# A change to a kernel

A Trainium2 kernel in raw Bass. Each change is traced through the code before it is run; then its result is given, and at the end why.

## The inputs

From the reference program:

~~~python
D_MODEL = 1024
BATCH = 1
SEQ = 2048
DEPTH = 1
N_MIXERS = 4
N_HEADS = 16
HEAD_DIM = D_MODEL // N_HEADS
D_FF = ((8 * D_MODEL // 3 + 127) // 128) * 128
SHORT_CONV_K = 3
CONFORMER_K = 31
FFN_CONV_K = 3
FOX_Q_BLOCK = 128
MOBA_BLOCK = 256
MOBA_TOPK = 3
MOBA_Q_CHUNK = 64
ALIBI_MAX_EXP = 8.0
RMS_EPS = 1e-6
LN_EPS = 1e-5
NEG_INF = -1e30
kernel_name = 'hybrid_interleaved_conv_fox_moba_block'
_drawn_inputs = setup_inputs
def setup_inputs(seed: int = 0) -> dict:
    key = jax.random.key(seed)
    ks = iter(jax.random.split(key, 40))
    f32 = jnp.float32
    D = D_MODEL
    def w(shape, fan_in, mult=1.0):
        return jax.random.normal(next(ks), shape, f32) * (mult * fan_in ** -0.5)
    def gain(shape):
        return 1.0 + 0.02 * jax.random.normal(next(ks), shape, f32)
    def bias(shape):
        return 0.02 * jax.random.normal(next(ks), shape, f32)
    n_a, n_b, n_c, n_d = [len(range(m, DEPTH, N_MIXERS)) for m in range(N_MIXERS)]
    return {
        'x': jax.random.normal(next(ks), (BATCH, SEQ, D), f32),
        'c': jax.random.normal(next(ks), (BATCH, D), f32),
        'ln_mix_g': gain((DEPTH, D)),
        'ln_ffn_g': gain((DEPTH, D)),
        'ada_w': w((DEPTH, D, 6 * D), D, 0.5),
        'ada_b': bias((DEPTH, 6 * D)),
        'ffn_up': w((DEPTH, D, 2 * D_FF), D),
        'ffn_conv': w((DEPTH, FFN_CONV_K, D_FF), FFN_CONV_K),
        'ffn_down': w((DEPTH, D_FF, D), D_FF),
        'sc_in': w((n_a, D, 3 * D), D),
        'sc_conv': w((n_a, SHORT_CONV_K, D), SHORT_CONV_K),
        'sc_out': w((n_a, D, D), D),
        'cf_in': w((n_b, D, 2 * D), D),
        'cf_dw': w((n_b, CONFORMER_K, D), CONFORMER_K),
        'cf_dw_b': bias((n_b, D)),
        'cf_ln_g': gain((n_b, D)),
        'cf_ln_b': bias((n_b, D)),
        'cf_out': w((n_b, D, D), D),
        'fox_in': w((n_c, D, 3 * D + N_HEADS), D),
        'fox_bf': jax.random.uniform(next(ks), (n_c, N_HEADS), f32, 1.0, 4.0),
        'fox_qn': gain((n_c, HEAD_DIM)),
        'fox_kn': gain((n_c, HEAD_DIM)),
        'fox_out': w((n_c, D, D), D),
        'moba_in': w((n_d, D, 3 * D), D),
        'moba_qn': gain((n_d, HEAD_DIM)),
        'moba_kn': gain((n_d, HEAD_DIM)),
        'moba_out': w((n_d, D, D), D),
    }
def setup_inputs(seed=0):
    import zlib
    import numpy as np
    out = dict(_drawn_inputs(seed))
    spreads = {}
    factors = {'ln_mix_g': 4.511, 'ln_ffn_g': 39.138}
    for name, (base, spread) in spreads.items():
        noise = np.random.default_rng([zlib.crc32(name.encode()), seed]).standard_normal(out[name].shape)
        drawn = base * np.exp(spread * noise) if base else spread * noise
        out[name] = jnp.asarray(drawn.astype(out[name].dtype))
    for name, factor in factors.items():
        out[name] = (out[name] * factor).astype(out[name].dtype)
    return out
~~~

## The kernel

This version passes the check below. Parts that the changes do not touch are left out, as marked.

~~~python
from contextlib import ExitStack
import concourse.bass as bass
from concourse import mybir
F32 = mybir.dt.float32
F32R = mybir.dt.float32r
BF16 = mybir.dt.bfloat16
ALU = mybir.AluOpType
ACT = mybir.ActivationFunctionType
P = 128
RMS_EPS = 1e-6
HALVES = 2
BLOCK = 512
KIB = 1024
def decoder_layer(nc, x, c, ln_mix_g, ln_ffn_g, ada_w, ada_b, ffn_up, ffn_conv, ffn_down,
                  sc_in, sc_conv, sc_out, out):
    _, SEQ, D = x.shape
    F = ffn_down.shape[1]
    SPAN = SEQ // HALVES
    NK = D // P
    NF = F // P
    NB = SPAN // BLOCK
    NT = SPAN // P
    TB = BLOCK // P
# ... lines 24 to 30 left out
    UNITS = UB + UC + UP + UE + 2
# ... lines 32 to 48 left out
    ada_v = ada_w[0].rearrange("(k p) n -> k p n", p=P)
    with ExitStack() as ctx:
        arena_base = (nc.sbuf_base + 63) // 64 * 64
        arena_bytes = 204 * KIB
        ctx.enter_context(nc.sbuf_tensor("arena", [P, (arena_bytes + 64) // 4], F32))
        at = [arena_base]
# ... lines 55 to 61 left out
        h_hi = place("h_hi", [P, NB, NK, BLOCK], F32R, region(32 * KIB))
        h_lo_at = region(32 * KIB)
        h_lo = place("h_lo", [P, NB, NK, BLOCK], F32R, h_lo_at)
# ... lines 65 to 69 left out
        Y_at = region(32 * KIB)
# ... lines 71 to 77 left out
        gated = place("gated", [P, 2, BLOCK], F32, YS_at + 2 * (SPAN + 8) * 4)
        m_at = x1_at + 32 * KIB - (SPAN + 8) * 4
        m = place("m", [P, SPAN + 8], F32, m_at)
        ada_sum = place("ada_sum", [P, 2 * D], F32, x1_at + 16 * KIB)
        stage_y = place("stage_y", [P, TB, D], F32, Y_at + 16 * KIB)
# ... lines 83 to 89 stand in the diff
        square_out = place("square_out", [P, D], BF16, scratch_at)
        tmp = place("tmp", [P, BLOCK], F32, scratch_at + 2 * KIB)
        ident = place("ident", [P, P], F32, region(512))
        ones = place("ones", [P, P], F32, region(512))
        vec_rows = place("vec_rows", [P, 2, P], F32, region(1024))
        V_ADA, V_C = 0, 6 * NK
        V_GM, V_GF = V_C + NK, V_C + 2 * NK
        V_SC = V_GF + NK
        ROWS0 = V_SC + TAPS * NK
        V_FC, ROWS1 = ROWS0, TAPS * NF
        cols = place("cols", [P, ROWS0 + ROWS1], F32, region(4 * (ROWS0 + ROWS1)))
        cond = place("cond", [P, NK], F32, region(32))
        scale_c = place("scale_c", [P, 2, NK], F32, region(64))
        shift_c = place("shift_c", [P, 2, NK], F32, region(64))
        mod_tmp = place("mod_tmp", [P, NK], F32, region(32))
# ... lines 105 to 108 left out
        m_halo = place("m_halo", [P, NK, 2], F32, region(NK * 8))
        u_halo = place("u_halo", [P, NF, 2], F32, region(NF * 8))
        ps = ctx.enter_context(nc.psum_tensor("ps", [P, 8, BLOCK], F32))
        def sem(name):
            return ctx.enter_context(nc.semaphore(name))
# ... lines 114 to 119 stand in the diff
        raw_loaded = [sem(f"raw_loaded{i}") for i in range(2)]
        w_hi_made, w_ready, w_used, gate_folded = sem("w_hi_made"), sem("w_ready"), sem("w_used"), sem("gate_folded")
        load_turns, split_turns = sem("load_turns"), sem("split_turns")
        x_staged = [sem(f"x_staged{i}") for i in range(NT)]
        squared, rstd_made, rstd_step = sem("squared"), sem("rstd_made"), sem("rstd_step")
# ... lines 125 to 130 stand in the diff
        mixer_done, mixer_scaled, x1_made = sem("mixer_done"), sem("mixer_scaled"), sem("x1_made")
        x1_loaded = [sem(f"x1_loaded{i}") for i in range(NB)]
        up_done, u_tapped, ffn_conv_step = sem("up_done"), sem("u_tapped"), sem("ffn_conv_step")
        convolved, silu_made, gated_made = sem("convolved"), sem("silu_made"), sem("gated_made")
# ... lines 135 to 153 stand in the diff
        block = ctx.enter_context(nc.Block())
        @block.sync
# ... lines 156 to 166 stand in the diff
                    sp.wait_ge(w_ready, n - 1)
                    sp.sem_inc(load_turns, 1)
                sp.dma_start(raw[:, r, :] if len(src.shape) == 2 else
                             raw[:, r, :].rearrange("p (a b) -> p a b", a=src.shape[1]),
                             src).then_inc(raw_loaded[r], 16)
            def sc_in_stripe(chunk, j):
                return sc_in_v[:, :, bass.ds(((j + 1) % 3) * D + chunk * P, P)]
            def up_stripe(chunk, j):
                return up_v[:, :, bass.ds(j * F + chunk * P, P)]
            def load_x(h, t):
                if h > 0 and t == 0:
                    sp.wait_ge(up_done, 2 * ITEMS * h)
                if h > 0 and t == TB:
                    sp.wait_ge(down_done, DOWNS * (GROUPS * h - 1))
                sp.dma_start(stage_of(0, t), x_t[NT * h + t]).then_inc(x_staged[t], 16)
# ... lines 182 to 188 left out
            for h in range(HALVES):
                U = UNITS * h
                if h == 0:
                    rows(vec_rows[V_ADA:V_C, 0, :], ada_b[0])
                    rows(vec_rows[V_C:V_GM, 0, :], c[0])
                    rows(vec_rows[V_GM:V_GF, 0, :], ln_mix_g[0])
# ... lines 195 to 208 stand in the diff
                    load_ada(1, range(4, 8))
                    load_raw(1, sc_in_stripe(1, 2), 5)
                    for j in range(6, 9):
                        load_raw(j % 2, sc_in_stripe(j // 3, j % 3), j)
                    load_ada(2, range(4))
# ... lines 214 to 221 left out
                if h == 0:
                    sp.wait_ge(mod_made, len(VECTORS))
                else:
                    sp.wait_ge(out_stored, 16 * NT * h)
                load_residual(h, 0)
                for i in range(UC):
                    dh, s = divmod(i, NK // 2)
                    load_raw(i % 2, sc_out_v[:, 2 * s:2 * s + 2, dh * BLOCK:(dh + 1) * BLOCK], U + C0 + i)
                    if i == 4:
                        sp.wait_ge(y_made, NK * NB * (h + 1))
# ... lines 232 to 251 left out
                for t in range(NT):
                    sp.wait_ge(down_added, DOWNS * (GROUPS * (h + 1) - 1) + 2 * t + 2 + 4)
                    sp.dma_start(out_t[NT * h + t], x1[:, t, :]).then_inc(out_stored, 16)
            sp.wait_ge(out_stored, 16 * NT * HALVES)
        @block.gpsimd
        def _(pool):
# ... lines 258 to 265 left out
            def split(n, n2, slot, used, gate=None):
                r, m = n2
                pool.wait_ge(raw_loaded[r], 16 * (m + 1))
                if used is not None:
                    pool.wait_ge(w_used, used)
                if gate is not None:
                    pool.tensor_tensor(raw[:, r, :], raw[:, r, :], gate_row[:, 1, :], ALU.mult).then_inc(gate_folded, 1)
                    pool.wait_ge(gate_folded, gate)
                pool.sem_inc(split_turns, 1)
                pool.tensor_scalar(w_hi[:, slot, :], raw[:, r, :], 1.0, 1.0, ALU.mult, ALU.mult).then_inc(w_hi_made, 1)
                pool.wait_ge(w_hi_made, n + 1)
                pool.tensor_tensor(w_lo[:, slot, :], raw[:, r, :], w_hi[:, slot, :].bitcast(F32),
                                   ALU.subtract).then_inc(w_ready, 1)
            def take_rstd(h, stage, t):
                i = tile_index(h, stage, t)
                pool.wait_ge(squared, i + 1)
                pool.tensor_scalar(mean_sq[:, i:i + 1], sumsq[:, i:i + 1], 1.0 / D, RMS_EPS,
# ... lines 283 to 297 stand in the diff
                split(U + i + extra, (i % 2, (U + i) // 2 + extra_raw), slot_of(i), used, gate)
            for h in range(HALVES):
                U = UNITS * h
# ... lines 301 to 317 stand in the diff
                        split_at(U, i, 6 * pair, 3 * pair)
                for i in range(C0, P0):
                    split_at(U, i)
                take_rstd(h, 1, 0)
# ... lines 322 to 337 left out
                if h == 0:
                    pool.wait_ge(mod_made, len(VECTORS))
# ... lines 340 to 348 left out
        def _(act):
            def square(h, stage, t):
                i = tile_index(h, stage, t)
                if stage == 0:
                    act.wait_ge(x_staged[t], 16 * (h + 1))
                    src = stage_of(stage, t)
                else:
                    act.wait_ge(x1_made, 2 * NT * h + NT + t + 1)
                    src = x1[:, t, :]
                if i > 0:
                    act.wait_ge(squared, i)
                act.activation(square_out[:], src, ACT.Square, accum_out=sumsq[:, i:i + 1]).then_inc(squared, 1)
            def norm(h, stage, t):
                i = tile_index(h, stage, t)
# ... lines 363 to 381 stand in the diff
                    act.activation(y[:, bass.ds(chunk, 1), b * BLOCK:(b + 1) * BLOCK],
                                   m[:, 2 + b * BLOCK:2 + (b + 1) * BLOCK].unsqueeze(1), ACT.Copy,
                                   scale=cols[:, bass.ds(V_SC + 2 * NK + chunk, 1)]).then_inc(m_tapped, 1)
            def make_y_hi(h, n):
                dh, grp, s = n // 8, n // 4 % 2, n % 4
                if n < 2:
                    act.wait_ge(y_made, NB * (NK * h + NK - 1))
                elif n == 3:
                    act.wait_ge(y_made, NB * NK * (h + 1) - 1)
                elif n == 4:
                    act.wait_ge(y_made, NB * NK * (h + 1))
# ... lines 393 to 396 left out
            def ffn_item(h, q, qe, chunk, chunk_e, b, par, j):
# ... lines 398 to 404 left out
                if b == NB - 1 and h + 1 < HALVES:
                    act.activation(u_halo[:, bass.ds(ce, 1), :].rearrange("p a b -> p (a b)"),
                                   ps[:, u_bank, BLOCK - 2:BLOCK], ACT.Copy)
                act.activation(gated[:, pp, :], ps[:, u_bank, :], ACT.Copy,
                               scale=cols[:, bass.ds(V_FC + 2 * NF + ce, 1)]).then_inc(u_tapped, 1)
                act.wait_ge(convolved, Q + 1)
# ... lines 411 to 416 stand in the diff
            act.wait_ge(cols_made, 1)
            act.activation(cond[:], cols[:, V_C:V_GM], ACT.Silu).then_inc(cond_made, 1)
            def norm_block(h, stage, t0):
                square(h, stage, t0)
                for t in range(t0 + 1, t0 + TB):
                    square(h, stage, t)
# ... lines 423 to 436 stand in the diff
                square(h, 1, 0)
                square(h, 1, 1)
                norm(h, 1, 0)
                make_y_hi(h, 14)
# ... lines 441 to 461 left out
                if h + 1 < HALVES:
# ... lines 463 to 467 left out
                        norm(h + 1, 0, TB + t - 1)
                        square(h + 1, 0, TB + t)
                    norm(h + 1, 0, NT - 1)
                    for t in range(TB, NT):
# ... lines 472 to 489 stand in the diff
                dve.wait_ge(mod_reduced, v + 1)
                if kind == "gate":
                    dve.wait_ge(gate_bias_loaded, 32)
                    dve.tensor_tensor(gate_row[:, which, 0:BLOCK], ps[:, sum_bank(v), :], gate_row[:, which, 0:BLOCK], ALU.add)
                    dve.tensor_tensor(gate_row[:, which, BLOCK:D], ps[:, sum_bank(v) + 1, :], gate_row[:, which, BLOCK:D],
                                      ALU.add).then_inc(mod_made, 1)
# ... lines 496 to 522 stand in the diff
                def yb(b):
                    return y[:, bass.ds(chunk, 1), b * BLOCK:(b + 1) * BLOCK].rearrange("p a n -> p (a n)")
                halo = m_halo[:, bass.ds(chunk, 1), :].rearrange("p a n -> p (a n)")
# ... lines 526 to 532 stand in the diff
                    dve.wait_ge(m_tapped, N + NB * chunk + b + 1)
                    dve.scalar_tensor_tensor(out=yb(b), in0=m[:, 1 + b * BLOCK:1 + (b + 1) * BLOCK], scalar=tap(1),
                                             in1=yb(b), op0=ALU.mult, op1=ALU.add).then_inc(conv_step, 1)
                if h + 1 < HALVES:
                    dve.tensor_copy(halo, m[:, SPAN:SPAN + 2])
                for b in range(NB):
                    dve.wait_ge(conv_step, 2 * N + 2 * NB * chunk + b + 1)
                    dve.scalar_tensor_tensor(out=yb(b), in0=m[:, b * BLOCK:(b + 1) * BLOCK], scalar=tap(0),
                                             in1=yb(b), op0=ALU.mult, op1=ALU.add).then_inc(conv_step, 1)
                if last:
                    make_y_lo(h, 0)
# ... lines 544 to 550 stand in the diff
                dve.wait_ge(y_hi_made, 16 * h + n + 1)
                dve.tensor_tensor(y_lo[:, n % 2], y[:, 2 * s:2 * s + 2, grp * BLOCK:(grp + 1) * BLOCK],
                                  y_hi[:, n % 2].bitcast(F32), ALU.subtract).then_inc(y_split, 1)
            def residual(h, group):
                dh, grp = divmod(group, 2)
                cut = slice(dh * BLOCK, (dh + 1) * BLOCK)
                if h == 0 and group == 0:
                    dve.wait_ge(mod_made, len(VECTORS))
                if dh == 0:
                    dve.wait_ge(x1_loaded[grp], 16 * (h + 1))
                for i in range(TB):
# ... lines 562 to 566 left out
                    dve.tensor_tensor(tmp[:], ps[:, 4 + i, :], gate_row[:, 0, cut], ALU.mult).then_inc(mixer_scaled, 1)
                    dve.wait_ge(mixer_scaled, n + 1)
                    dve.tensor_tensor(x1[:, t, cut], tmp[:], x1[:, t, cut], ALU.add).then_inc(x1_made, 1)
            def ffn_item(h, q, qe, chunk, chunk_e, b, par, j):
# ... lines 571 to 577 left out
                dve.scalar_tensor_tensor(out=g, in0=us[:, j, 1 + b * BLOCK:1 + (b + 1) * BLOCK], scalar=tap(1),
                                         in1=g, op0=ALU.mult, op1=ALU.add).then_inc(ffn_conv_step, 1)
                dve.wait_ge(ffn_conv_step, Q + 1)
                dve.scalar_tensor_tensor(out=g, in0=us[:, j, b * BLOCK:(b + 1) * BLOCK], scalar=tap(0),
                                         in1=g, op0=ALU.mult, op1=ALU.add).then_inc(convolved, 1)
                dve.wait_ge(silu_made, Q + 1)
                dve.wait_ge(up_done, 2 * Q + 2)
                dve.tensor_tensor(g, ps[:, 2 * pp + 1, :], g, ALU.mult).then_inc(gated_made, 1)
                dve.wait_ge(mid_hi_made, Q + 1)
                cut = slice(b * BLOCK, (b + 1) * BLOCK)
                dve.tensor_tensor(mid_lo[par][:, j, cut], g, mid_hi[par][:, j, cut].bitcast(F32),
                                  ALU.subtract).then_inc(mid_ready, 1)
            def add_down(h, g, ge, next_a=False):
                N = DOWNS * (GROUPS * h + g + ge)
                for r in range(DOWNS):
                    t, dh = divmod(r, 2)
                    cut = slice(dh * BLOCK, (dh + 1) * BLOCK)
                    dve.wait_ge(down_done, N + r + 1)
                    dve.tensor_tensor(x1[:, t, cut], ps[:, 4 + r % 4, :], x1[:, t, cut], ALU.add).then_inc(down_added, 1)
                    if next_a and dh == 1 and t in NEXT_A:
                        modulate(h + 1, 0, NEXT_A.index(t))
            dve.sem_inc(down_added, 4)
            dve.wait_ge(const_made, 1)
# ... lines 601 to 609 stand in the diff
            for h in range(HALVES):
                if h == 0:
# ... lines 612 to 618 stand in the diff
                    with dve.Fori(4, NK - 1) as chunk:
                        stage_b(h, chunk)
                else:
                    dve.wait_ge(out_stored, 16 * NT * h)
                    with dve.Fori(0, NK - 1) as chunk:
# ... lines 624 to 650 left out
        def _(pe):
            def products(bank, pairs, start=True, stop=True, gone=(), first_done=None):
                last = len(pairs) - 1
                gone = list(gone)
                for i, ((s_hi, s_lo), (v_hi, v_lo)) in enumerate(pairs):
                    a = pe.matmul(ps[:, bank, :], s_hi, v_hi, start=start and i == 0, stop=False)
                    b = pe.matmul(ps[:, bank, :], s_hi, v_lo, start=False, stop=False)
                    op = pe.matmul(ps[:, bank, :], s_lo, v_hi, start=False, stop=stop and i == last)
                    if i == 0:
                        for done, signal in zip((a, b), gone):
                            done.then_inc(signal, 1)
# ... lines 662 to 690 stand in the diff
                    for i in range(2):
                        op = pe.matmul(ps[:, sum_bank(v) + i, :], ones[:], part[:, i * BLOCK:(i + 1) * BLOCK],
                                       start=True, stop=True)
                else:
                    for k in range(NK):
# ... lines 696 to 701 stand in the diff
                for j in range(3):
                    pe.wait_ge(w_ready, UNITS * h + 3 * chunk + j + 1)
# ... lines 704 to 714 stand in the diff
                slot = slot_of(C0 + 4 * dh + s)
                gone = [y_used] if n > 0 else [w_used]
                if n > 0 and (n - 1) // 4 % 2 == 1:
                    gone.append(w_used)
                if grp == 0:
                    pe.wait_ge(w_ready, UNITS * h + C0 + 4 * dh + s + 1)
                pe.wait_ge(y_split, 16 * h + n + 1)
                for i in range(TB):
                    if s == 0 and n > 0:
                        pe.wait_ge(x1_made, 16 * h + n - TB + i + 1)
                    cut = slice(i * P, (i + 1) * P)
# ... lines 726 to 731 left out
            def up_part(h, q, qe, i, ie, j, b, gone):
                if j == 0 and q >= 2:
                    pe.wait_ge(gated_made, ITEMS * h + q + qe - 1)
                if b == 0:
                    pe.wait_ge(w_ready, UNITS * h + i + ie + 1)
                project(slot_of(i), b, 2 * (q % 2) + j, (w_used,) if gone else ()).then_inc(up_done, 1)
            def down(h, g, ge, i, ie, par, next_a=False):
                N = DOWNS * (GROUPS * h + g + ge)
                slots = slot_of(i), slot_of(i + 1)
                pe.wait_ge(w_ready, UNITS * h + i + ie + 2)
                pe.wait_ge(mid_ready, ITEMS * h + 4 * (g + ge) + 4)
                for r in range(DOWNS):
                    t, dh = divmod(r, 2)
                    cut = slice(t * P, (t + 1) * P)
                    pe.wait_ge(down_added, N + r + 1)
                    products(4 + r % 4, [((mid_hi[par][:, j, cut], mid_lo[par][:, j, cut]),
                                          (w_hi[:, slots[j], dh * BLOCK:(dh + 1) * BLOCK],
                                           w_lo[:, slots[j], dh * BLOCK:(dh + 1) * BLOCK])) for j in range(2)],
                             gone=(w_used,) if r == 0 else (),
                             first_done=w_used if r == DOWNS - 1 else None).then_inc(down_done, 1)
                    if next_a and dh == 1 and t in NEXT_A:
                        if t == NEXT_A[0]:
                            pe.wait_ge(gated_made, ITEMS * (h + 1))
                        transpose_tile(h + 1, 0, NEXT_A.index(t))
            pe.wait_ge(const_made, 1)
            pe.wait_ge(vec_loaded, 16 * 6)
            pe.transpose(ps[:, 2, 0:ROWS0], vec_rows[0:ROWS0, 0, :], ident[0:ROWS0, 0:ROWS0])
# ... lines 759 to 774 stand in the diff
                    with pe.Fori(4, NK) as chunk:
                        stage_b(h, chunk)
                else:
                    stage_b(h, 0, True)
# ... lines 779 to 788 left out
                pe.wait_ge(h_ready, tile_index(h, 1, TB - 1) + 1)
# ... lines 790 to 797 left out
                pe.wait_ge(h_ready, tile_index(h, 1, NT - 1) + 1)
# ... lines 799 to 829 left out
~~~

## The check

Each version is built for the chip and then run in the instruction-level simulator with its race detector on. The run must end, and the outputs must be finite and agree with the reference within bounds. A version can fail by a data race, a semaphore race, a deadlock, NaN or inf, wrong values, a read of memory that it has not written, or a refusal by the build. The simulator fills memory that was never written with NaN and refuses most reads of bytes that still belong to an earlier tile. The race detector takes semaphore waits and drains, with what follows from them, as order. Queue order serves between TensorE's matmuls and transposes, except in the row-tile case below; on another engine it does not order a compute instruction's write after an earlier compute instruction's read, whatever the distance. It also counts as data races, when nothing orders them, two engines on one PSUM bank and 32-partition quadrant, reads included; two matmuls from different row tiles of one tiling mode into one bank and quadrant; and two Pool instructions in which different Q7 cores both read or both write the same 16 partitions, the cores being counted from each operand's start partition. A wait on an engine's compute instruction covers its earlier compute instructions. Most reads of SBUF or PSUM bytes last written under another tensor's name are refused, padding included.

## Change 1, to the kernel above

~~~diff
--- before.py
+++ after.py
@@ -83,7 +83,7 @@
         stage_h = place("stage_h", [P, TB, D], F32, h_lo_at + 16 * KIB)
         ada_tile = [place(f"ada_tile{i}", [P, 2 * D], F32, start + (i % 2) * 8 * KIB)
                     for i, start in enumerate((YS_at, YS_at, x1_at, x1_at,
-                                               arena_base, arena_base, arena_base + 16 * KIB, arena_base + 16 * KIB))]
+                                               Y_at, Y_at, arena_base + 16 * KIB, arena_base + 16 * KIB))]
         gate_row = place("gate_row", [P, 2, D], F32, region(8 * KIB))
         scratch_at = region(4 * KIB)
         c_copy = place("c_copy", [P, NB, BLOCK], F32, scratch_at)
@@ -114,6 +114,7 @@
         vec_loaded, gate_bias_loaded = sem("vec_loaded"), sem("gate_bias_loaded")
         const_made, ident_zeroed = sem("const_made"), sem("ident_zeroed")
         vec_transposed, cols_made, cond_made = sem("vec_transposed"), sem("cols_made"), sem("cond_made")
+        early_ada_loaded = [sem(f"early_ada_loaded{i}") for i in range(8)]
         ada_loaded = [sem(f"ada_loaded{i}") for i in range(8)]
         ada_used, mod_reduced, mod_made = sem("ada_used"), sem("mod_reduced"), sem("mod_made")
         mod_step = sem("mod_step")
@@ -125,6 +126,8 @@
         normed, transposed = sem("normed"), sem("transposed")
         modulated, modulated_act = sem("modulated"), sem("modulated_act")
         h_hi_made, h_ready = sem("h_hi_made"), sem("h_ready")
+        early_transposed, early_hi_made, early_ready = sem("early_transposed"), sem("early_hi_made"), sem("early_ready")
+        first_modulated = [sem("first_modulated"), sem("first_modulated_act")]
         proj_done, c_copied, m_made = sem("proj_done"), sem("c_copied"), sem("m_made")
         m_tapped, conv_step, y_made = sem("m_tapped"), sem("conv_step"), sem("y_made")
         y_hi_made, y_split, y_used = sem("y_hi_made"), sem("y_split"), sem("y_used")
@@ -135,19 +138,32 @@
         mid_hi_made, mid_ready = sem("mid_hi_made"), sem("mid_ready")
         down_done, down_added, out_stored = sem("down_done"), sem("down_added"), sem("out_stored")
         VECTORS = [("shift", 0), ("scale", 0), ("gate", 0), ("shift", 1), ("scale", 1), ("gate", 1)]
-        PAIRS = 3
         def ada_place(p, k):
             return (k, 1) if p == 0 else (k % 4, 2 * p + k // 4)
+        def ada_count(p, k):
+            return 2 * NK + NK * (p - 1) + k
+        def half_of_pair(t, f):
+            return t[:, f * D:(f + 1) * D].rearrange("p (v n) -> p v n", v=2)
         def tile_index(h, stage, t):
             return 2 * NT * h + NT * stage + t
         def stage_of(stage, t):
             return (stage_h if t < TB else stage_y)[:, t % TB, :]
-        def banks_of(h, stage, t):
+        def by_halves(h, stage, t):
+            return h == 0 and stage == 0 and t < TB
+        def mod_count(h, stage, t):
+            return tile_index(h, stage, t) + 1 - TB
+        def first_mod_count(t, f):
+            return 2 * f + t // 2 + 1
+        def bank_of(h, stage, t, k):
+            if by_halves(h, stage, t):
+                return t
             if h == 0 and stage == 0:
-                return 2 * (t if t < TB else t % 2)
-            return (4 if stage == 1 and t >= TB else 0) + 2 * (t % 2)
+                return ((2, 3), (1, 5))[t % 2][k // 4]
+            return (4 if stage == 1 and t >= TB else 0) + 2 * (t % 2) + k // 4
+        def proj_count(h, chunk, j, b, first=False):
+            return 2 * 3 * NK * h + 2 * 3 * chunk + (3 * b + j if first else 2 * j + b) + 1
         def sum_bank(v):
-            return 6 + v if v < 2 else 2
+            return 7 if v < 2 else 2
         ITEMS = NF * NB
         DOWNS = 2 * NT
         NEXT_A = (0, 1, 2, 3, 5, 6, 7)
@@ -156,11 +172,16 @@
         def _(sp):
             def rows(dst, src):
                 sp.dma_start(dst, src.rearrange("(r n) -> r n", n=P)).then_inc(vec_loaded, 16)
+            def load_first_ada(f, ks):
+                for k in ks:
+                    src = ada_v[k][:, 0:2 * D].rearrange("p (v n) -> p v n", v=2)
+                    sp.dma_start(half_of_pair(ada_tile[k], f),
+                                 src[:, :, f * BLOCK:(f + 1) * BLOCK]
+                                 ).then_inc((early_ada_loaded, ada_loaded)[f][k], 16)
             def load_ada(p, ks):
                 for k in ks:
                     i, _ = ada_place(p, k)
-                    if p > 0:
-                        sp.wait_ge(ada_used, NK * p + k - 3 if p > 1 or k >= 4 else NK)
+                    sp.wait_ge(ada_used, ada_count(p, k) - 4 + 1)
                     sp.dma_start(ada_tile[i][:], ada_v[k][:, 2 * p * D:2 * (p + 1) * D]).then_inc(ada_loaded[i], 16)
             def load_raw(r, src, n):
                 if not (isinstance(n, int) and n < 2):
@@ -195,14 +216,16 @@
                     rows(vec_rows[V_GF:V_SC, 0, :], ln_ffn_g[0])
                     rows(vec_rows[V_SC:ROWS0, 0, :], sc_conv[0].rearrange("a n -> (a n)"))
                     rows(vec_rows[0:ROWS1, 1, :], ffn_conv[0].rearrange("a n -> (a n)"))
-                    load_ada(0, range(NK))
+                    load_first_ada(0, range(NK - 1))
                     load_raw(0, sc_in_stripe(0, 0), 0)
+                    load_first_ada(0, [NK - 1])
+                    load_raw(1, sc_in_stripe(0, 1), 1)
+                    load_first_ada(1, range(NK))
                     for t in range(TB, NT):
                         load_x(h, t)
-                    load_raw(1, sc_in_stripe(0, 1), 1)
+                    load_raw(0, sc_in_stripe(0, 2), 2)
                     for i, v in enumerate((2, 5)):
                         sp.dma_start(gate_row[:, i, :], ada_b[:, v * D:(v + 1) * D].broadcast_to([P, D])).then_inc(gate_bias_loaded, 16)
-                    load_raw(0, sc_in_stripe(0, 2), 2)
                     load_ada(1, range(4))
                     load_raw(1, sc_in_stripe(1, 0), 3)
                     load_raw(0, sc_in_stripe(1, 1), 4)
@@ -283,15 +306,20 @@
                                    ALU.mult, ALU.add).then_inc(rstd_step, 1)
                 pool.wait_ge(rstd_step, i + 1)
                 pool.tensor_tensor(rstd[:, i:i + 1], mean_sq[:, i:i + 1], minus_half[:], ALU.pow).then_inc(rstd_made, 1)
-            def make_h_lo(h, stage, t):
+            def make_h_lo(h, stage, t, early=False):
                 i = tile_index(h, stage, t)
                 b, tt = divmod(t, TB)
                 cut = slice(tt * P, tt * P + P)
-                pool.wait_ge(h_hi_made, i + 1)
+                ks = range(NK)
+                if by_halves(h, stage, t):
+                    ks = range(NK // 2) if early else range(NK // 2, NK)
+                pool.wait_ge(early_hi_made if early else h_hi_made, i + 1)
                 if t >= TB:
                     pool.wait_ge(h_ready, i)
-                pool.tensor_tensor(h_lo[:, b, :, cut], stage_of(stage, t).rearrange("p (k n) -> p k n", k=NK),
-                                   h_hi[:, b, :, cut].bitcast(F32), ALU.subtract).then_inc(h_ready, 1)
+                ks = slice(ks[0], ks[-1] + 1)
+                pool.tensor_tensor(h_lo[:, b, ks, cut], stage_of(stage, t).rearrange("p (k n) -> p k n", k=NK)[:, ks],
+                                   h_hi[:, b, ks, cut].bitcast(F32), ALU.subtract
+                                   ).then_inc(early_ready if early else h_ready, 1)
             def split_at(U, i, extra=0, extra_raw=0, gate=None):
                 o = occupant_of(i)
                 used = None if U + o < 0 else U + o + 1 + extra
@@ -301,17 +329,21 @@
                 for t in range(TB):
                     take_rstd(h, 0, t)
                 split_at(U, 0)
+                if h == 0:
+                    for t in range(TB):
+                        make_h_lo(h, 0, t, early=True)
                 split_at(U, 1)
-                if h == 0:
-                    for t in range(TB, NT):
-                        take_rstd(h, 0, t)
                 for t in range(TB):
                     make_h_lo(h, 0, t)
                     if h > 0:
                         take_rstd(h, 0, TB + t)
+                if h == 0:
+                    for t in range(TB, NT):
+                        take_rstd(h, 0, t)
+                    split_at(U, 2)
                 for t in range(TB, NT):
                     make_h_lo(h, 0, t)
-                for i in range(2, 6):
+                for i in range(3 if h == 0 else 2, 6):
                     split_at(U, i)
                 with pool.Fori(0, NK // 2 - 1) as pair:
                     for i in range(6, 12):
@@ -363,19 +395,23 @@
                 act.wait_ge(rstd_made, i + 1)
                 src = stage_of(stage, t) if stage == 0 else x1[:, t, :]
                 act.activation(stage_of(stage, t), src, ACT.Copy, scale=rstd[:, i:i + 1]).then_inc(normed, 1)
-            def modulate(h, stage, t):
+            def modulate(h, stage, t, early=False):
                 i = tile_index(h, stage, t)
-                bank = banks_of(h, stage, t)
+                ks = range(NK // 2, NK)
+                done = modulated_act
+                if by_halves(h, stage, t):
+                    ks = range(NK // 2) if early else range(NK // 2, NK)
+                    done = first_modulated[1]
                 dst = stage_of(stage, t)
-                act.wait_ge(transposed, i + 1)
-                for k in range(NK // 2, NK):
-                    op = act.activation(dst[:, k * P:(k + 1) * P], ps[:, bank + 1, (k % 4) * P:(k % 4 + 1) * P],
+                act.wait_ge(early_transposed if early else transposed, i + 1)
+                for k in ks:
+                    op = act.activation(dst[:, k * P:(k + 1) * P], ps[:, bank_of(h, stage, t, k), (k % 4) * P:(k % 4 + 1) * P],
                                         ACT.Identity, scale=scale_c[:, stage, k:k + 1], bias=shift_c[:, stage, k:k + 1])
-                op.then_inc(modulated_act, 1)
-            def stage_b(h, chunk):
+                op.then_inc(done, 1)
+            def stage_b(h, chunk, first=False):
                 N = NB * NK * h
                 for b in range(NB):
-                    act.wait_ge(proj_done, 6 * NK * h + 6 * chunk + b + 1)
+                    act.wait_ge(proj_done, proj_count(h, chunk, 0, b, first))
                     act.activation(c_copy[:, b, :], ps[:, 4 + b, :], ACT.Copy).then_inc(c_copied, 1)
                 for b in range(NB):
                     act.wait_ge(m_made, N + NB * chunk + b + 1)
@@ -411,6 +447,7 @@
                 act.activation(gated[:, pp, :], gated[:, pp, :], ACT.Silu).then_inc(silu_made, 1)
                 act.wait_ge(gated_made, Q + 1)
                 act.activation(mid_hi[par][:, j, b * BLOCK:(b + 1) * BLOCK], gated[:, pp, :], ACT.Copy).then_inc(mid_hi_made, 1)
+            act.wait_ge(vec_loaded, 16 * 6)
             for t in range(TB):
                 act.dma_start(stage_of(0, t), x_t[t]).then_inc(x_staged[t], 16)
             act.wait_ge(const_made, 1)
@@ -423,14 +460,19 @@
                     norm(h, stage, t - 1)
                 norm(h, stage, t0 + TB - 1)
             norm_block(0, 0, 0)
+            act.wait_ge(mod_made, 1)
+            for t in range(1, TB, 2):
+                modulate(0, 0, t, early=True)
             act.wait_ge(mod_made, 2)
-            for t in range(TB):
+            for t in range(1, TB, 2):
                 modulate(0, 0, t)
             norm_block(0, 0, TB)
             for t in range(TB, NT):
                 modulate(0, 0, t)
             for h in range(HALVES):
-                with act.Fori(0, NK) as chunk:
+                if h == 0:
+                    stage_b(h, 0, first=True)
+                with act.Fori(1 if h == 0 else 0, NK) as chunk:
                     stage_b(h, chunk)
                 for n in range(14):
                     make_y_hi(h, n)
@@ -472,18 +514,33 @@
                         modulate(h + 1, 0, t)
         @block.vector
         def _(dve):
+            def add_product(ada_sum, tile, k, n):
+                if k == 0:
+                    dve.tensor_scalar(ada_sum, tile, cond[:, k:k + 1], None, ALU.mult).then_inc(ada_used, 1)
+                else:
+                    dve.wait_ge(ada_used, n)
+                    dve.scalar_tensor_tensor(out=ada_sum, in0=tile, scalar=cond[:, k:k + 1], in1=ada_sum,
+                                             op0=ALU.mult, op1=ALU.add).then_inc(ada_used, 1)
+            def first_ada_products(f, ks):
+                for k in ks:
+                    dve.wait_ge((early_ada_loaded, ada_loaded)[f][k], 16)
+                    add_product(ada_sum[:, f * D:(f + 1) * D], ada_tile[k][:, f * D:(f + 1) * D], k, NK * f + k)
             def ada_products(p, ks):
                 for k in ks:
                     i, m = ada_place(p, k)
                     dve.wait_ge(ada_loaded[i], 16 * m)
                     if k == 0:
-                        if p > 0:
-                            dve.wait_ge(mod_reduced, 2 * p)
-                        dve.tensor_scalar(ada_sum[:], ada_tile[i][:], cond[:, k:k + 1], None, ALU.mult).then_inc(ada_used, 1)
-                    else:
-                        dve.wait_ge(ada_used, NK * p + k)
-                        dve.scalar_tensor_tensor(out=ada_sum[:], in0=ada_tile[i][:], scalar=cond[:, k:k + 1],
-                                                 in1=ada_sum[:], op0=ALU.mult, op1=ALU.add).then_inc(ada_used, 1)
+                        dve.wait_ge(mod_reduced, 2 * p)
+                    add_product(ada_sum[:], ada_tile[i][:], k, ada_count(p, k))
+            def first_mod_vectors(f):
+                ks = slice(f * NK // 2, (f + 1) * NK // 2)
+                shift, scale = (ps[:, sum_bank(0), (2 * f + v) * 4:(2 * f + v + 1) * 4] for v in range(2))
+                dve.wait_ge(mod_reduced, f + 1)
+                dve.tensor_tensor(shift_c[:, 0, ks], shift, cols[:, V_ADA:V_ADA + NK][:, ks], ALU.add)
+                dve.tensor_tensor(mod_tmp[:, ks], scale, cols[:, V_ADA + NK:V_ADA + 2 * NK][:, ks], ALU.add).then_inc(mod_step, 1)
+                dve.wait_ge(mod_step, f + 1)
+                dve.scalar_tensor_tensor(out=scale_c[:, 0, ks], in0=mod_tmp[:, ks], scalar=1.0,
+                                         in1=cols[:, V_GM:V_GF][:, ks], op0=ALU.add, op1=ALU.mult).then_inc(mod_made, 1)
             def mod_vector(v):
                 kind, which = VECTORS[v]
                 bias = cols[:, V_ADA + v * NK:V_ADA + (v + 1) * NK]
@@ -496,27 +553,37 @@
                 elif kind == "shift":
                     dve.tensor_tensor(shift_c[:, which, :], ps[:, sum_bank(v), 0:NK], bias, ALU.add).then_inc(mod_made, 1)
                 else:
-                    gain = cols[:, V_GF:V_SC] if which else cols[:, V_GM:V_GF]
                     dve.tensor_tensor(mod_tmp[:], ps[:, sum_bank(v), 0:NK], bias, ALU.add).then_inc(mod_step, 1)
-                    dve.wait_ge(mod_step, which + 1)
-                    dve.scalar_tensor_tensor(out=scale_c[:, which, :], in0=mod_tmp[:], scalar=1.0, in1=gain,
-                                             op0=ALU.add, op1=ALU.mult).then_inc(mod_made, 1)
-            def modulate(h, stage, t):
+                    dve.wait_ge(mod_step, 3)
+                    dve.scalar_tensor_tensor(out=scale_c[:, which, :], in0=mod_tmp[:], scalar=1.0,
+                                             in1=cols[:, V_GF:V_SC], op0=ALU.add, op1=ALU.mult).then_inc(mod_made, 1)
+            def modulate(h, stage, t, early=False):
                 i = tile_index(h, stage, t)
-                bank = banks_of(h, stage, t)
+                ks, made = range(NK // 2), range(NK)
+                halves = by_halves(h, stage, t)
+                if halves:
+                    made = range(NK // 2) if early else range(NK // 2, NK)
+                    ks = made if t % 2 == 0 else ()
                 dst = stage_of(stage, t)
-                dve.wait_ge(transposed, i + 1)
-                for k in range(NK // 2):
+                if len(ks):
+                    dve.wait_ge(early_transposed if early else transposed, i + 1)
+                for k in ks:
                     op = dve.tensor_scalar(dst[:, k * P:(k + 1) * P],
-                                           ps[:, bank + k // 4, (k % 4) * P:(k % 4 + 1) * P],
+                                           ps[:, bank_of(h, stage, t, k), (k % 4) * P:(k % 4 + 1) * P],
                                            scale_c[:, stage, k:k + 1], shift_c[:, stage, k:k + 1], ALU.mult, ALU.add)
-                op.then_inc(modulated, 1)
+                if len(ks):
+                    op.then_inc(first_modulated[0] if halves else modulated, 1)
                 b, tt = divmod(t, TB)
-                dve.wait_ge(modulated, i + 1)
-                dve.wait_ge(modulated_act, i + 1)
-                dve.tensor_copy(h_hi[:, b, :, tt * P:tt * P + P],
-                                dst.rearrange("p (k n) -> p k n", k=NK)).then_inc(h_hi_made, 1)
-            def stage_b(h, chunk, last=False):
+                if halves:
+                    dve.wait_ge(first_modulated[t % 2], first_mod_count(t, 0 if early else 1))
+                else:
+                    dve.wait_ge(modulated, mod_count(h, stage, t))
+                    dve.wait_ge(modulated_act, mod_count(h, stage, t))
+                made = slice(made[0], made[-1] + 1)
+                dve.tensor_copy(h_hi[:, b, made, tt * P:tt * P + P],
+                                dst.rearrange("p (k n) -> p k n", k=NK)[:, made]
+                                ).then_inc(early_hi_made if early else h_hi_made, 1)
+            def stage_b(h, chunk, first=False, last=False):
                 N = NB * NK * h
                 def tap(w):
                     return cols[:, bass.ds(V_SC + w * NK + chunk, 1)]
@@ -526,7 +593,7 @@
                 dve.tensor_copy(m[:, 0:2], halo)
                 for b in range(NB):
                     dve.wait_ge(c_copied, N + NB * chunk + b + 1)
-                    dve.wait_ge(proj_done, 6 * NK * h + 6 * chunk + NB + b + 1)
+                    dve.wait_ge(proj_done, proj_count(h, chunk, 1, b, first))
                     dve.tensor_tensor(m[:, 2 + b * BLOCK:2 + (b + 1) * BLOCK], ps[:, 6 + b, :], c_copy[:, b, :],
                                       ALU.mult).then_inc(m_made, 1)
                 for b in range(NB):
@@ -544,7 +611,7 @@
                     make_y_lo(h, 1)
                 for b in range(NB):
                     dve.wait_ge(conv_step, 2 * N + 2 * NB * chunk + NB + b + 1)
-                    dve.wait_ge(proj_done, 6 * NK * h + 6 * chunk + 2 * NB + b + 1)
+                    dve.wait_ge(proj_done, proj_count(h, chunk, 2, b, first))
                     dve.tensor_tensor(yb(b), ps[:, b, :], yb(b), ALU.mult).then_inc(y_made, 1)
             def make_y_lo(h, n):
                 grp, s = n // 4 % 2, n % 4
@@ -601,9 +668,14 @@
             dve.wait_ge(vec_transposed, 1)
             dve.tensor_copy(cols[:], ps[:, 2, 0:ROWS0 + ROWS1]).then_inc(cols_made, 1)
             dve.wait_ge(cond_made, 1)
-            ada_products(0, range(NK))
-            mod_vector(0)
-            mod_vector(1)
+            first_ada_products(0, range(NK))
+            first_ada_products(1, range(NK - TB))
+            first_mod_vectors(0)
+            dve.wait_ge(mod_made, 1)
+            for t in range(TB):
+                modulate(0, 0, t, early=True)
+                first_ada_products(1, [NK - TB + t])
+            first_mod_vectors(1)
             dve.wait_ge(mod_made, 2)
             for t in range(NT):
                 modulate(0, 0, t)
@@ -612,7 +684,7 @@
                     for chunk in range(4):
                         p, part = 1 + chunk // 2, chunk % 2
                         ada_products(p, range(4 * part, 4 * part + 4))
-                        stage_b(h, chunk)
+                        stage_b(h, chunk, first=chunk == 0)
                         if part == 1:
                             mod_vector(2 * p)
                             mod_vector(2 * p + 1)
@@ -662,29 +734,43 @@
                         if first_done is not None:
                             op.then_inc(first_done, 1)
                 return op
-            def project(slot, b, bank, gone=()):
+            def project(slot, b, bank, gone=(), ks=range(NK)):
                 return products(bank, [((w_hi[:, slot, k * P:(k + 1) * P], w_lo[:, slot, k * P:(k + 1) * P]),
-                                        (h_hi[:, b, k, :], h_lo[:, b, k, :])) for k in range(NK)], gone=gone)
-            def transpose_tile(h, stage, t):
+                                        (h_hi[:, b, k, :], h_lo[:, b, k, :])) for k in ks],
+                                ks[0] == 0, ks[-1] == NK - 1, gone=gone)
+            def transpose_tile(h, stage, t, early=False):
                 i = tile_index(h, stage, t)
-                bank = banks_of(h, stage, t)
                 src = stage_of(stage, t)
                 pe.wait_ge(normed, i + 1)
-                if h == 0 and stage == 0 and t == 3:
-                    pe.wait_ge(mod_made, 2)
+                ks = range(NK)
+                if by_halves(h, stage, t):
+                    ks = range(NK // 2) if early else range(NK // 2, NK)
+                    if not early:
+                        pe.wait_ge(first_modulated[t % 2], first_mod_count(t, 0))
                 if stage == 1 and t == TB:
                     pe.wait_ge(x1_made, 16 * h + 16)
-                before = [u for u in range(t) if banks_of(h, stage, u) == bank]
-                if before:
-                    pe.wait_ge(modulated, tile_index(h, stage, before[-1]) + 1)
-                    pe.wait_ge(modulated_act, tile_index(h, stage, before[-1]) + 1)
-                for k in range(NK):
-                    op = pe.transpose(ps[:, bank + k // 4, (k % 4) * P:(k % 4 + 1) * P],
+                before = [u for u in range(t) if bank_of(h, stage, u, 0) == bank_of(h, stage, t, 0)]
+                if before and by_halves(h, stage, before[-1]):
+                    for engine in range(2):
+                        pe.wait_ge(first_modulated[engine], first_mod_count(TB - 1, 1))
+                elif before:
+                    pe.wait_ge(modulated, mod_count(h, stage, before[-1]))
+                    pe.wait_ge(modulated_act, mod_count(h, stage, before[-1]))
+                for k in ks:
+                    op = pe.transpose(ps[:, bank_of(h, stage, t, k), (k % 4) * P:(k % 4 + 1) * P],
                                       src[:, k * P:(k + 1) * P], ident[:])
-                op.then_inc(transposed, 1)
+                op.then_inc(early_transposed if early else transposed, 1)
+            def first_reduce_mod(f):
+                pe.wait_ge(ada_used, NK * (f + 1))
+                for v in range(2):
+                    for k in range(NK // 2):
+                        at = (2 * f + v) * 4 + k
+                        op = pe.matmul(ps[:, sum_bank(0), at:at + 1], ada_sum[:, f * D:(f + 1) * D][:, v * BLOCK + k * P:v * BLOCK + (k + 1) * P],
+                                       ones[:, 0:1], start=True, stop=True)
+                op.then_inc(mod_reduced, 1)
             def reduce_mod(v):
                 part = ada_sum[:, v % 2 * D:(v % 2 + 1) * D]
-                pe.wait_ge(ada_used, NK * (v // 2 + 1))
+                pe.wait_ge(ada_used, ada_count(v // 2, NK))
                 if v > 2:
                     pe.wait_ge(mod_made, v)
                 if VECTORS[v][0] == "gate":
@@ -696,6 +782,26 @@
                         op = pe.matmul(ps[:, sum_bank(v), k:k + 1], part[:, k * P:(k + 1) * P], ones[:, 0:1],
                                        start=True, stop=True)
                 op.then_inc(mod_reduced, 1)
+            def first_chunk():
+                early, late = range(NK // 2), range(NK // 2, NK)
+                banks = (4, 6, 0)
+                pe.wait_ge(early_ready, TB)
+                for j in range(2):
+                    pe.wait_ge(w_ready, j + 1)
+                    project(j, 0, banks[j], ks=early)
+                first_reduce_mod(1)
+                for t in range(TB):
+                    transpose_tile(0, 0, t)
+                pe.wait_ge(h_ready, TB)
+                for j in range(2):
+                    project(j, 0, banks[j], ks=late).then_inc(proj_done, 1)
+                for t in range(TB, NT):
+                    transpose_tile(0, 0, t)
+                pe.wait_ge(w_ready, 3)
+                project(2, 0, banks[2]).then_inc(proj_done, 1)
+                pe.wait_ge(h_ready, NT)
+                for j in range(3):
+                    project(j, 1, banks[j] + 1, (w_used,) if j > 0 else ()).then_inc(proj_done, 1)
             def stage_b(h, chunk, first=False):
                 N = NB * NK * h
                 free = (c_copied, m_made, y_made)
@@ -704,11 +810,11 @@
                     for b in range(NB):
                         if first and j == 0:
                             pe.wait_ge(h_ready, tile_index(h, 0, TB * b + TB - 1) + 1)
-                            if h > 0 and b == 0:
+                            if b == 0:
                                 pe.wait_ge(down_added, DOWNS * GROUPS * h + 4)
                         if not first:
                             pe.wait_ge(free[j], N + NB * (chunk - 1) + b + 1)
-                        gone = (w_used,) if b == 0 and not (first and j == 0 and h == 0) else ()
+                        gone = (w_used,) if b == 0 else ()
                         project(j, b, (4, 6, 0)[j] + b, gone).then_inc(proj_done, 1)
             def mixer_step(h, n):
                 dh, grp, s = n // 8, n // 4 % 2, n % 4
@@ -759,16 +865,15 @@
             pe.transpose(ps[:, 2, ROWS0:ROWS0 + ROWS1], vec_rows[0:ROWS1, 1, :], ident[0:ROWS1, 0:ROWS1]
                          ).then_inc(vec_transposed, 1)
             pe.wait_ge(cols_made, 1)
-            for t in range(3):
-                transpose_tile(0, 0, t)
-            reduce_mod(0)
-            reduce_mod(1)
-            for t in range(3, NT):
-                transpose_tile(0, 0, t)
+            for t in range(TB):
+                transpose_tile(0, 0, t, early=True)
+            first_reduce_mod(0)
             for h in range(HALVES):
                 if h == 0:
+                    first_chunk()
                     for chunk in range(4):
-                        stage_b(h, chunk, chunk == 0)
+                        if chunk > 0:
+                            stage_b(h, chunk)
                         if chunk % 2 == 1:
                             reduce_mod(chunk + 1)
                             reduce_mod(chunk + 2)
~~~

### Trace

1. Hunks in order.
- `ada_tile` 4 and 5 move from `arena_base` to `Y_at`.
- New semaphores: `early_ada_loaded`, `early_transposed`, `early_hi_made`, `early_ready`, `first_modulated`.
- Helpers: `bank_of`, `mod_count`, `first_mod_count`, `proj_count`, `ada_count`; `sum_bank` becomes 7 or 2.
- SP: pair 0 loads in two column halves; raw 2 moves up; new `ada_used` wait.
- Pool: early `make_h_lo`; take_rstd 4..7 and split 2 reordered.
- ACT: `vec_loaded` wait, early modulate, peeled `stage_b`.
- DVE: half products, `first_mod_vectors`, early modulate, `first` argument.
- PE: half transposes, `first_reduce_mod`, `first_chunk`.

2. Space under the ada tiles. D=1024, so a tile is 8 KiB. Tiles 4 and 5 fill `Y_at` 0..16 KiB, and `stage_y` starts at `Y_at + 16 * KIB`. Tiles 6 and 7 lie on `h_hi` b=1, which DVE writes for t>=4. Could that write pass their reads? `first_mod_vectors(1)` waits `mod_reduced` 2, and PE gives that after `pe.wait_ge(ada_used, NK * (f + 1))` = 16, so all first-pair reads have finished. ACT's first `y` write, over tile 4, follows `act.wait_ge(mod_made, 2)`, which has the same chain behind it.

3. Layout of the halves. The source `[P,2,1024]` is cut at f*512, and the destination `t[:, f*D:(f+1)*D]` is viewed as `[P,2,512]`. Half f therefore holds 512 shift columns, then 512 scale columns. The reduction reads `v*BLOCK + k*P` and writes column (2f+v)*4+k: 0..7 for f=0 and 8..15 for f=1. `first_mod_vectors` reads the same four-column groups into ks 0..3 or 4..7. The values line up.

4. Ada counts. f=0 gives 1..8 and f=1 gives 9..16. Pair 1, k=0 reloads tile 0 after `ada_used` 16-4+1=13; its last read was 9. k=3 waits 16 against 12. k=4 waits 17, exactly pair 1's k=0. Pair 2, k=0 waits 21, pair 1's k=4. `ada_loaded[i]` is at 16 after f=1, and `ada_place` gives m=2,3 and then 4,5. `reduce_mod(2)` waits 24. Pair 1's first product overwrites `ada_sum` after `mod_reduced` 2. The semaphore arithmetic is consistent.

5. Mod vectors. `mod_made` goes 1, 2, then v=2..5 bring it to 6 = `len(VECTORS)`. `mod_step` goes 1, 2 and the FFN scale waits 3. Is there a bank 7 clash between DVE's f=0 read and PE's f=1 write? PE first waits `early_ready` 4; Pool needed `early_hi_made`, which DVE raises only after its own `dve.wait_ge(mod_made, 1)`. The read is complete. `mod_tmp` halves are disjoint, and the later full write follows the `mod_made` 2 wait.

6. Early tiles, t=0..3, bank t. DVE takes t=0,2 and ACT t=1,3. `first_modulated[t%2]` needs 1,1,2,2 early and 3,3,4,4 late, and each engine increments twice per half. The late transpose reuses bank t after `pe.wait_ge(first_modulated[t % 2], first_mod_count(t, 0))`, that is after the early read. The in-place `stage_h` writes touch only k columns whose transposes have been signalled. `early_transposed` and `transposed` each count t+1. DVE copies an odd tile only after ACT's increment, so `h_hi` sees written data.

7. Pool's early subtraction writes `h_lo[:, 0, 0:4, cut]`, while `stage_h` sits in `h_lo` b=1, so they are disjoint. For t=4 the write over `stage_h` waits `h_ready` 4, which covers Pool's earlier reads; DVE, ACT and PE reads lie behind `h_hi_made`.

8. Partial sums in PSUM. Early projection opens banks 4 and 6 with start on k=0 and no stop. Until the late half, PE writes bank 7 (`first_reduce_mod(1)`) and banks 0..3 (late transposes). The Trainium skill's PSUM page says a first matmul clears written bits over its own bank and quadrants only, so the bits of banks 4 and 6 survive. The late part starts with `start` false (`ks[0]` is 4) and adds.

9. Later transposes. t=4 uses banks 2,3; t=5 uses 1,5; 6 and 7 repeat those. For t=4, `before` is [2], and both `first_modulated` must reach 4, which frees banks 0..3. t=6 finds `before[-1]`=4 and waits `modulated` 1. t=7 waits 2. Bank 5 is still closed to projection then; `project(0,1,5)` comes after `pe.wait_ge(h_ready, NT)`, behind DVE's `modulated` and `modulated_act` 4. Bank 0 for j=2 was freed by the 4-counts. Bank 7 for j=1, b=1 is reached after the f=1 DVE read.

10. `mod_count` elsewhere: h=0 stage 1 t=0 gives 8+1-4=5 after four counted tiles. h=1 stage 0 t=0 gives 13, after 4+8. The printed waits agree.

11. Projection counts. PE increments in the order j0b0, j1b0, j2b0, j0b1, j1b1, j2b1 = 1..6; `proj_count` with `first` gives 3b+j+1, the same. ACT and DVE both pass `first` for chunk 0 only. Other chunks get 2j+b+1, equal to the old constants 1, NB+1 and 2NB+1.

12. `w_used`. Increments sit on the first matmul of j=1,b=1 and j=2,b=1. PE completes matmuls in order by the TensorE page, so the first means slot 0 is finished with both blocks, the second slot 1. Chunk 1's j=0 frees slot 2. The old total of two is kept, and split 3 waits 1.

13. Could the new order deadlock? Pool: rstd 0..3, split 0, early lows, split 1, late lows, rstd 4..7, split 2, lows 4..7. PE early needs `w_ready` 2 and `early_ready`; late lows need late transposes, which need only early modulates and the earlier projections. Transposes 4..7 need rstd 4..7, placed before split 2. SP's raw 2 waits `w_ready` 1, from split 0, and needs nothing SP issues later. ACT's `vec_loaded` 96 counts the six row loads, which SP issues first. DVE's early t=1 wait needs ACT, which needs only `mod_made` 1. No cycle appears.

14. One open place: DVE's `stage_b` now has `first` before `last`. The call that sets `last` is in left-out lines, so whether it is by keyword cannot be read; no failure can be drawn from it. Other uses of the changed helpers in left-out lines are equally unseen.

15. Operands: half copies, `[P,4,128]` subtractions, and one-column fp32 matmuls like those already present; all start at partition 0. Thirteen semaphores are added; the printed names stay far below 256.

16. Weighing: no fault was found. The riskiest new access is the split accumulation in banks 4 and 6 beside the reuse of banks 1, 3 and 5; the bank choice and `pe.wait_ge(h_ready, NT)` close it. The forecast is a pass, with remaining doubt in the unseen `last` call.

Verdict before the run: it passes the check (chance of passing: 86 in 100).

### Result

The version passed the check.

## Why change 1 passed

A near version failed with a data race:

~~~text
PsumBankConflict: PSUM bank conflict (core 0): DVE READ(ps) and the earlier Activation READ(ps) both use PSUM bank 0, partitions 0-31, and nothing orders them: the earlier instruction is Activation instruction #14 and engine DVE is only synchronized with Activation instructions through #13.
Prior Instruction I-1703 : ACT Activation wait:S[early_transposed]>=1 out=[dt.float32@stage_h_67_set+256:[[4096, 128], [1, 128]]] in=[dt.float32@ps_set+256:[[4096, 128], [1, 128]], dt.float32@shift_c_86_set+2:[[16, 128], [1, 1]], dt.float32@scale_c_85_set+2:[[16, 128], [1, 1]], 0] func=ActivationFunctionType.Identity 
[cut]
~~~

From that version to this one (the hunks that bear on the fault; 3 others are left out):

~~~diff
--- before.py
+++ after.py
@@ -395,6 +399,8 @@
                 i = tile_index(h, stage, t)
                 ks = range(NK // 2, NK)
+                done = modulated_act
                 if by_halves(h, stage, t):
-                    ks = range(2, 4) if early else range(6, 8)
+                    ks = range(NK // 2) if early else range(NK // 2, NK)
+                    done = first_modulated[1]
                 dst = stage_of(stage, t)
                 act.wait_ge(early_transposed if early else transposed, i + 1)
@@ -456,8 +462,8 @@
             norm_block(0, 0, 0)
             act.wait_ge(mod_made, 1)
-            for t in range(TB):
+            for t in range(1, TB, 2):
                 modulate(0, 0, t, early=True)
             act.wait_ge(mod_made, 2)
-            for t in range(TB):
+            for t in range(1, TB, 2):
                 modulate(0, 0, t)
             norm_block(0, 0, TB)
@@ -555,17 +561,23 @@
                 i = tile_index(h, stage, t)
                 ks, made = range(NK // 2), range(NK)
-                if by_halves(h, stage, t):
-                    ks, made = (range(0, 2), range(0, 4)) if early else (range(4, 6), range(4, 8))
+                halves = by_halves(h, stage, t)
+                if halves:
+                    made = range(NK // 2) if early else range(NK // 2, NK)
+                    ks = made if t % 2 == 0 else ()
                 dst = stage_of(stage, t)
-                done = early_modulated if early else modulated
-                dve.wait_ge(early_transposed if early else transposed, i + 1)
+                if len(ks):
+                    dve.wait_ge(early_transposed if early else transposed, i + 1)
                 for k in ks:
                     op = dve.tensor_scalar(dst[:, k * P:(k + 1) * P],
                                            ps[:, bank_of(h, stage, t, k), (k % 4) * P:(k % 4 + 1) * P],
                                            scale_c[:, stage, k:k + 1], shift_c[:, stage, k:k + 1], ALU.mult, ALU.add)
-                op.then_inc(done, 1)
+                if len(ks):
+                    op.then_inc(first_modulated[0] if halves else modulated, 1)
                 b, tt = divmod(t, TB)
-                dve.wait_ge(done, i + 1)
-                dve.wait_ge(early_modulated_act if early else modulated_act, i + 1)
+                if halves:
+                    dve.wait_ge(first_modulated[t % 2], first_mod_count(t, 0 if early else 1))
+                else:
+                    dve.wait_ge(modulated, mod_count(h, stage, t))
+                    dve.wait_ge(modulated_act, mod_count(h, stage, t))
                 made = slice(made[0], made[-1] + 1)
                 dve.tensor_copy(h_hi[:, b, made, tt * P:tt * P + P],
@@ -735,13 +747,14 @@
                     ks = range(NK // 2) if early else range(NK // 2, NK)
                     if not early:
-                        pe.wait_ge(early_modulated, t + 1)
-                        pe.wait_ge(early_modulated_act, t + 1)
+                        pe.wait_ge(first_modulated[t % 2], first_mod_count(t, 0))
                 if stage == 1 and t == TB:
                     pe.wait_ge(x1_made, 16 * h + 16)
                 before = [u for u in range(t) if bank_of(h, stage, u, 0) == bank_of(h, stage, t, 0)]
-                if before:
-                    n = max(before[-1], TB - 1) if h == 0 and stage == 0 else before[-1]
-                    pe.wait_ge(modulated, tile_index(h, stage, n) + 1)
-                    pe.wait_ge(modulated_act, tile_index(h, stage, n) + 1)
+                if before and by_halves(h, stage, before[-1]):
+                    for engine in range(2):
+                        pe.wait_ge(first_modulated[engine], first_mod_count(TB - 1, 1))
+                elif before:
+                    pe.wait_ge(modulated, mod_count(h, stage, before[-1]))
+                    pe.wait_ge(modulated_act, mod_count(h, stage, before[-1]))
                 for k in ks:
                     op = pe.transpose(ps[:, bank_of(h, stage, t, k), (k % 4) * P:(k % 4 + 1) * P],
~~~

The easiest place to break was the split of tiles 0 to 3 between DVE and ACT, because `bank_of` now puts both halves of a tile in one bank, `return t`. The check, and the Trainium skill's PSUM page, count two engines on one bank and 32-partition quadrant as a conflict, reads included.

The near version split each half by columns: ACT `range(2, 4) if early else range(6, 8)`, DVE `range(0, 2)` and `range(4, 6)`. Before its reads, each engine's `modulate` waited only on the same transpose, so nothing ordered their reads of one bank. The message shows this at bank 0: an ACT activation reading `ps_set+256` (columns from 256, so k=2) after `early_transposed` 1, against an unordered DVE read, likely the tile 0 `tensor_scalar`, whose own line is cut.

Here each bank has one reader: DVE's `ks = made if t % 2 == 0 else ()` and ACT's `for t in range(1, TB, 2)`. `first_modulated[t % 2]` then carries each owner's count, 1,1,2,2 early and 3,3,4,4 late, so PE rewrites bank t only after its owner's early read. Tiles 4 to 7 keep DVE and ACT in separate banks: 2 and 3, or 1 and 5.

The trace in hindsight. The forecast was right. Step 6 decided it by giving each bank t one owner, but never stated the rule that two engines' reads collide; step 16 ranked the accumulation in banks 4 and 6 as riskiest instead.

False words, both in step 13. "which needs only `mod_made` 1": ACT's early tile 1 also waits `early_transposed` 2. "which need only early modulates and the earlier projections": late transposes also wait `normed` 1 to 4 and queue behind `first_reduce_mod(1)`, which waits `ada_used` 16. Neither adds a cycle.

The other counts recompute. Step 2's `y` and `h_hi` placement and step 12's "split 3 waits 1" rest on left-out lines. The pass settles step 14's `last` doubt for the simulator; the chip is not run.

To carry over. When a change packs a tile's halves into one PSUM bank, check that work once split by columns between DVE and ACT is now split by bank or ordered by a wait, since even two reads of one bank and quadrant collide.
